# A change to a kernel

A Trainium2 kernel in raw Bass. Each change is traced through the code before it is run; then its result is given, and at the end why.

## The inputs

From the reference program:

~~~python
D_MODEL = 1024
BATCH = 1
SEQ = 256
DEPTH = 1
CHUNK = 64
CONV_WIDTH = 1024
CONV_K = 3
SSM_WIDTH = 512
SSM_GROUP = 16
SSM_GROUPS = SSM_WIDTH // SSM_GROUP
SSM_STATE = 64
DT_MIN = 1e-3
DT_MAX = 1e-1
N_BRANCHES = 2
IN_COLS = 3 * CONV_WIDTH + SSM_WIDTH + N_BRANCHES * D_MODEL
N_EXPERT_GROUPS = 4
EXPERTS_PER_GROUP = 8
N_EXPERTS = N_EXPERT_GROUPS * EXPERTS_PER_GROUP
EXPERT_FF = 512
TOP_K_INNER = 2
EPS = 1e-6
kernel_name = "hybrid_conv_s5_hiermoe_block"
_drawn_inputs = setup_inputs
def setup_inputs(seed: int = 0) -> dict:
    key = jax.random.key(seed)
    ks = jax.random.split(key, 24)
    f32 = jnp.float32
    nrm = lambda k, shape, scale: jax.random.normal(k, shape, f32) * scale
    L_, D = DEPTH, D_MODEL
    G, N, H = SSM_GROUPS, SSM_STATE, SSM_GROUP
    return {
        "x": nrm(ks[0], (BATCH, SEQ, D), 1.0),
        "norm_mix": 1.0 + nrm(ks[1], (L_, D), 0.01),
        "w_in": nrm(ks[2], (L_, D, IN_COLS), D ** -0.5),
        "conv_w": nrm(ks[3], (L_, CONV_K, 1, CONV_WIDTH), CONV_K ** -0.5),
        "conv_b": nrm(ks[4], (L_, CONV_WIDTH), 0.01),
        "w_conv_out": nrm(ks[5], (L_, CONV_WIDTH, D), CONV_WIDTH ** -0.5),
        "ssm_a_re": -0.5 + nrm(ks[6], (L_, G, N), 0.01),
        "ssm_a_im": jnp.pi * jnp.arange(N, dtype=f32)[None, None, :] + nrm(ks[7], (L_, G, N), 0.01),
        "ssm_log_dt": jax.random.uniform(ks[8], (L_, G), f32, math.log(DT_MIN), math.log(DT_MAX)),
        "ssm_b_re": nrm(ks[9], (L_, G, N, H), (2 * H) ** -0.5),
        "ssm_b_im": nrm(ks[10], (L_, G, N, H), (2 * H) ** -0.5),
        "ssm_c_re": nrm(ks[11], (L_, G, H, N), (2 * N) ** -0.5),
        "ssm_c_im": nrm(ks[12], (L_, G, H, N), (2 * N) ** -0.5),
        "ssm_d": nrm(ks[13], (L_, SSM_WIDTH), 1.0),
        "w_glu_a": nrm(ks[14], (L_, SSM_WIDTH, D), SSM_WIDTH ** -0.5),
        "w_glu_b": nrm(ks[15], (L_, SSM_WIDTH, D), SSM_WIDTH ** -0.5),
        "gate_bias": nrm(ks[16], (L_, N_BRANCHES, D), 0.01),
        "w_o": nrm(ks[17], (L_, D, D), D ** -0.5),
        "norm_ffn": 1.0 + nrm(ks[18], (L_, D), 0.01),
        "w_route_group": nrm(ks[19], (L_, D, N_EXPERT_GROUPS), D ** -0.5),
        "b_route_group": nrm(ks[20], (L_, N_EXPERT_GROUPS), 0.01),
        "w_route_expert": nrm(ks[21], (L_, D, N_EXPERTS), D ** -0.5),
        "b_route_expert": nrm(ks[22], (L_, N_EXPERTS), 0.01),
        "w_gate": nrm(jax.random.fold_in(ks[23], 0), (L_, N_EXPERTS, D, EXPERT_FF), D ** -0.5),
        "w_up": nrm(jax.random.fold_in(ks[23], 1), (L_, N_EXPERTS, D, EXPERT_FF), D ** -0.5),
        "w_down": nrm(jax.random.fold_in(ks[23], 2), (L_, N_EXPERTS, EXPERT_FF, D), EXPERT_FF ** -0.5),
        "norm_final": 1.0 + nrm(jax.random.fold_in(ks[23], 3), (D,), 0.01),
    }
def setup_inputs(seed=0):
    import zlib
    import numpy as np
    out = dict(_drawn_inputs(seed))
    spreads = {}
    factors = {'conv_b': 3.541,
     'ssm_a_re': 64.0,
     'ssm_log_dt': 16.452,
     'ssm_b_re': 25.32,
     'ssm_b_im': 17.075,
     'ssm_c_im': 12.059,
     'gate_bias': 8.0,
     'norm_ffn': 2.712,
     'b_route_group': 3.612,
     'b_route_expert': 8.0,
     'norm_final': 34.49,
     'ssm_a_im': 4.196,
     'ssm_c_re': 8.0}
    for name, (base, spread) in spreads.items():
        noise = np.random.default_rng([zlib.crc32(name.encode()), seed]).standard_normal(out[name].shape)
        drawn = base * np.exp(spread * noise) if base else spread * noise
        out[name] = __import__('jax').numpy.asarray(drawn.astype(out[name].dtype))
    for name, factor in factors.items():
        out[name] = (out[name] * factor).astype(out[name].dtype)
    return out
~~~

## The kernel

This version passes the check below. Parts that the changes do not touch are left out, as marked.

~~~python
from contextlib import ExitStack
import concourse.bass as bass
from concourse import mybir
D = 1024
T = 256
P = 128
KD = D // P
TB = T // P
SSM = 512
YB = SSM // P
GROUPS, STATE, GH = 32, 64, 16
ST = GROUPS * STATE // P
NEG, EG, NE = 4, 8, 32
FF = 512
KF = FF // P
EPS = 1e-6
UNIT = 4096
RING = 8
MIX_RING = 7
MIX_UNITS = 17
SLOTS = 32
PACK = P // SLOTS
PACKS = NE // PACK
PACK_UNITS = 12
ROUNDS = T // SLOTS
def expert_units_in_order():
    units = [(0, "pair", w) for w in range(8)] + [(0, "rows", c) for c in range(KF)]
    for pk in range(1, PACKS):
        units += [(pk, what, e) for what in ("gate", "up") for e in range(PACK)]
        if pk < PACKS - 1:
            units += [(pk, "down", e) for e in range(PACK)]
    last = PACKS - 1
    return units + [(last, "rows", c) for c in range(KF - 1)] + [(last, "half", h) for h in range(2)]
# ... lines 34 to 36 left out
PI_HI, PI_MID = 6.28125, 0.0019350051879882812
PI_LO = TWO_PI - PI_HI - PI_MID
ROUNDER = 12582912.0
# ... lines 40 to 48 stand in the diff
GATE_LAG = 2
def mixer_schedule():
    mains = []
# ... lines 52 to 58 left out
    mains += [("co", n) for n in range(KD)]
    order, step = [], 0
    for g, main in enumerate(mains):
        order.append(main)
        while step < ST + S5_LAG and g == 4 + step * 9 // 4:
            order.append(("s5", step))
# ... lines 65 to 72 stand in the diff
    bf16 = mybir.dt.bfloat16
    ALU = mybir.AluOpType
    ACT = mybir.ActivationFunctionType
# ... lines 76 to 78 left out
    with ctx:
        def sb(name, shape, dt=f32):
            return ctx.enter_context(nc.sbuf_tensor(name, shape, dt))
# ... lines 82 to 90 stand in the diff
        dt_t = sb("dt_t", [P, ST])
        eul = sb("eul", [P, ST])
        par_i = sb("par_i", [P, 1], i32)
        par = sb("par", [P, 2])
        ptmp = sb("ptmp", [P, 2, ST, 8])
        stat = sb("stat", [P, 12])
        halfneg = sb("halfneg", [P, 2])
        minus_one = sb("minus_one", [P, TB])
        wr = sb("wr", [P, KD, NEG + NE])
        br = sb("br", [P, NEG + NE])
        rs = sb("rs", [P, 16, TB])
        from_end = sb("from_end", [P, NE])
        slot_no = sb("slot_no", [P, SLOTS])
        member = sb("member", [P, TB, NE], bf16)
        upper16 = sb("upper16", [P, P], bf16)
        ones16 = sb("ones16", [P, P], bf16)
        cnt_f = sb("cnt_f", [P, 1])
        most = sb("most", [P, 1], i32)
        def region(name, n):
            flat = sb(name, [P, n])
            def view(at, *shape):
                size = 1
                for d in shape:
# ... lines 114 to 138 left out
        bld = z_region(0, 2, ST, GH)
        btmp = z_region(512, 4, ST, GH)
        cld = z_region(1536, 2, YB, STATE)
# ... lines 142 to 156 left out
        gate = conv_region(6 * T + 4, 2, T)
        rt = conv_region(0, TB, 12, NE)
        lg = rt[:, :, 2:4, :].rearrange("p b i n -> p b (i n)")[:, :, 0:N_LOGITS]
        lgT = conv_region(768, T)[0:N_LOGITS, :]
        sel = conv_region(768, TB, PACK, SLOTS)
        wsel = conv_region(1024, TB, PACK, SLOTS)
        wselT = conv_region(1280, TB, P)
        weight = conv_region(1536, TB, NE)
        rank = conv_region(1600, TB, NE)
        over_no = conv_region(1664, SLOTS)
        s5_region = region("s5_region", UNIT)
        BT = s5_region(0, YB, 2, P)
        CT = s5_region(1024, 2, YB, P)
        sprod = s5_region(2048, 2, 2, T)
        lowT = s5_region(3072, 2, ST, 16)
        highT = s5_region(3584, 2, ST, 16)
        extra1 = s5_region(0, UNIT)
        rot_region = region("rot_region", UNIT)
        rot = rot_region(0, 2, 2, 4, T)
        extra0 = rot_region(0, UNIT)
        bank = [ctx.enter_context(nc.psum_tensor(f"bank{i}", [P, 512], f32)) for i in range(8)]
        loaded = [sem(f"loaded{i}") for i in range(RING)]
        extra_in = [sem(f"extra_in{i}") for i in range(3)]
# ... lines 180 to 187 stand in the diff
        ffn_in = sem("ffn_in")
        fin_in = sem("fin_in")
        consts = sem("consts")
        pool_step = sem("pool_step")
        act_step = sem("act_step")
        dve_step = sem("dve_step")
        sumsq = sem("sumsq")
# ... lines 195 to 202 stand in the diff
        hT_dve = sem("hT_dve")
        u_psum = sem("u_psum")
        u_ready = sem("u_ready")
# ... lines 206 to 279 left out
        SLOT_ORDER = [RING, RING + 1] + [(MIX_UNITS + i) % MIX_RING for i in range(MIX_RING - 1)] + [MIX_RING, (MIX_UNITS - 1) % MIX_RING, RING + 2]
        slots = [(ring[:, i, :], loaded[i]) for i in range(RING)]
        slots += list(zip((extra0, extra1, extra2), extra_in))
        def slot_of(v):
            return SLOT_ORDER[v % len(SLOT_ORDER)]
        def units_before(pk, what=None):
            return sum(p < pk or (p == pk and what is not None and w in what) for p, w, _ in UNITS)
# ... lines 287 to 293 stand in the diff
            eng.wait_ge(loaded[u % MIX_RING], 16 * transfers_to(u % MIX_RING, range(u + 1)))
        def w8(u):
            return mix_slot(u).rearrange("p (k n) -> p k n", k=KD)
        def w4(u):
            return mix_slot(u).rearrange("p (k n) -> p k n", k=4)
        U_U, U_PARTS, U_CO, U_GLU, U_WO = 0, {"x": 1, "b": 2, "c": 3, "ga": 4, "gb": 5}, 11, (13, 15), (14, 16)
        def glu_half(u):
            return mix_slot(u).rearrange("p (i k n) -> p i k n", i=2, k=4)
# ... lines 302 to 307 left out
        def scaled_half(b, h):
            half = slice(512 * h, 512 * h + 512)
            return (h2[:, b, :, 64 * h:64 * h + 64].rearrange("p k q -> p q k"),
                    x_sb[:, b, half].rearrange("p (q k) -> p q k", k=KD),
                    g_ffn[:, half].rearrange("p (q k) -> p q k", k=KD))
        GATHER_PARTS, GATHER_BANKS = ((0, 1), (2, 3, 4), (5, 6, 7)), (4, 6, 7)
        def gathered(part):
            ks = GATHER_PARTS[part]
            return (xT[:, ks[0]:ks[-1] + 1, :],
                    bank[GATHER_BANKS[part]][:, 0:len(ks) * P].rearrange("p (k s) -> p k s", k=len(ks)))
# ... lines 318 to 380 stand in the diff
                    sp.wait_ge(residual_psum, 1)
                    sp.wait_ge(h2_ready, TB)
                elif slot_of(v) == MIX_RING:
# ... lines 384 to 390 stand in the diff
                        with sp.Fori(0, PACKS) as it:
                            base = ((rnd - 1) * PACKS + it + 1) * PACK_UNITS
                            sp.wait_ge(over_units, base)
                            for w in range(PACK_UNITS):
                                e = w % PACK
                                view, landed = ((gate_v, over_gate), (up_v, over_up), (down_v, over_down))[w // PACK]
                                if w == 2 * PACK:
                                    sp.wait_ge(over_units, base + PACK)
                                sp.dma_start(slots[w % (2 * PACK)][0].rearrange("p (e n) -> p e n", e=1),
                                             view[:, bass.ds(it * PACK + e, 1), :]).then_inc(landed, 16)
            sp.wait_ge(s_ready, ST)
            sp.wait_ge(q_used, ST)
            before_last = units_before(PACKS - 1)
            for v in range(before_last):
                load_expert_unit(v)
            sp.wait_ge(most_ready, 1)
            most_r = sp.value_load(most[0:1, 0:1], min_val=0, max_val=T)
            with sp.If(most_r > SLOTS):
                sp.wait_ge(expert_units, before_last)
                over_load()
                sp.wait_ge(over_done, 1)
            for v in range(before_last, len(UNITS)):
                load_expert_unit(v)
            for b in range(TB):
                sp.wait_ge(out_dve, b + 1)
                sp.wait_ge(out_act, b + 1)
                sp.dma_start(out[0, b * P:(b + 1) * P, :], o_sb[:, b, :]).then_inc(stored, 16)
            sp.wait_ge(stored, 16 * TB)
        @block.gpsimd
        def _(pool):
# ... lines 421 to 427 left out
            nc.gpsimd.memset(eul[:], EULER)
            nc.gpsimd.memset(ones[:], 1.0)
# ... lines 430 to 436 left out
            link(nc.gpsimd.memset(ident[:], 0.0))
            nc.gpsimd.affine_select(out=ident[:], in_=ident[:], compare_op=ALU.not_equal, fill=1.0, base=0,
                                    pattern=[[-1, P]], channel_multiplier=1).then_inc(consts, 1)
            nc.gpsimd.affine_select(out=upper16[:], in_=ones[:], compare_op=ALU.is_gt, fill=0.0, base=0,
                                    pattern=[[1, P]], channel_multiplier=-1)
            nc.gpsimd.iota(from_end[:], pattern=[[-1, NE]], base=NE, channel_multiplier=0,
                           allow_small_or_imprecise_dtypes=True)
            nc.gpsimd.iota(slot_no[:], pattern=[[1, SLOTS]], base=0, channel_multiplier=0,
                           allow_small_or_imprecise_dtypes=True).then_inc(slots_moved, 1)
# ... lines 446 to 453 stand in the diff
                s, sp = s_sb[:, t % 4], sprod[:, t % 2]
                pool.wait_ge(q_ready, t + 1)
                nc.gpsimd.tensor_tensor(s[:, 0, :], s[:, 0, :], sp[:, 1, :], ALU.subtract)
                nc.gpsimd.tensor_tensor(s[:, 1, :], s[:, 1, :], sp[:, 0, :], ALU.add).then_inc(s_ready, 1)
            for t in range(ST):
                state_sums(t)
            def route_weights():
# ... lines 461 to 464 left out
                link(nc.gpsimd.tensor_tensor(rs[:, 13, :], rs[:, 12, :], minus_one[:], ALU.pow))
                link(nc.gpsimd.tensor_tensor(rs[:, 14, :], rs[:, 13, :], rs[:, 9, :], ALU.mult))
                pool.wait_ge(member_ready, 1)
                nc.gpsimd.tensor_tensor(rt[:, :, 9, :], rt[:, :, 7, :], rs[:, 13, :].unsqueeze(2).to_broadcast([P, TB, NE]), ALU.mult)
                link(nc.gpsimd.tensor_tensor(rt[:, :, 10, :], rt[:, :, 8, :], rs[:, 14, :].unsqueeze(2).to_broadcast([P, TB, NE]), ALU.mult))
# ... lines 470 to 475 left out
            nc.gpsimd.tensor_tensor(stat[:, 4:6], stat[:, 2:4], halfneg[:], ALU.pow).then_inc(rstd, 1)
            route_weights()
            for b in range(TB):
                pool.wait_ge(meansq, 3 + b)
                nc.gpsimd.tensor_tensor(stat[:, 4 + b:5 + b], stat[:, 2 + b:3 + b], halfneg[:, 0:1], ALU.pow).then_inc(rstd, 1)
        @block.scalar
        def _(act):
# ... lines 483 to 487 left out
            for b in range(TB):
                act.dma_start(x_sb[:, b, :], x_in[0, b * P:(b + 1) * P, :]).then_inc(x_in_s[b], 16)
            for b in range(TB):
                act.wait_ge(x_in_s[b], 16)
# ... lines 492 to 510 stand in the diff
            for n in range(YB):
                act.wait_ge(u_psum, n - n % 2 + 2)
                nc.scalar.activation(uT[:, n, :], psum_half(4 + n), ACT.Copy).then_inc(u_ready, 1)
            act.wait_ge(bt_psum, 1)
            for i in range(2):
                ins = nc.scalar.activation(BT[:, :, i, :], bank[4 + i][:].rearrange("p (b n) -> p b n", b=YB), ACT.Copy)
            ins.then_inc(bt_ready, 1)
            def main(what, n):
                if what == "x":
# ... lines 520 to 522 left out
                    nc.scalar.activation(xs[:, n % 2, :], bank[2 * (n % 2)][:, 0:T], ACT.Copy).then_inc(xs_ready, 1)
                elif what == "ga":
                    act.wait_ge(ga_psum, n + 1)
                    nc.scalar.activation(mixed[:, n, :], bank[gate_bank("ga", n)][:, 0:T], ACT.Sigmoid,
                                         bias=cols[:, R_GATEB + n:R_GATEB + n + 1]).then_inc(ga_ready, 1)
                elif what == "gb":
                    act.wait_ge(gb_psum, n + 1)
                    nc.scalar.activation(gate_b[:, n, :], bank[gate_bank("gb", n)][:, 0:T], ACT.Sigmoid,
                                         bias=cols[:, R_GATEB + KD + n:R_GATEB + KD + n + 1]).then_inc(gb_ready, 1)
# ... lines 532 to 541 left out
            act.wait_ge(s_ready, ST)
            act.wait_ge(rot_ready, YB)
            for b in range(TB):
                act.dma_start(x_sb[:, b, :], x_in[0, b * P:(b + 1) * P, :]).then_inc(x_in_s[b], 16)
            act.dma_start(g_ffn, norm_ffn.to_broadcast([P, D])).then_inc(ffn_in, 16)
            for n in range(KD):
# ... lines 548 to 550 left out
                nc.scalar.activation(gate[:, n % 2, :], bank[2 * (n % 2)][:, 0:T], ACT.Sigmoid).then_inc(glu_sig, 1)
            act.wait_ge(glu_psum, 2 * KD)
            act.dma_start(g_fin, norm_final.unsqueeze(0).to_broadcast([P, D])).then_inc(fin_in, 16)
# ... lines 554 to 557 left out
            for k in EVEN_BANKS:
                act.wait_ge(h2T_psum, k - k % 2 + 2)
                nc.scalar.activation(hT[:, k, :], psum_half(8 + k), ACT.Copy).then_inc(hT_act, 1)
            act.wait_ge(h2T_psum, KD)
            act.wait_ge(rstd, 2)
            for b in range(TB):
                nc.scalar.activation(h2[:, b], h2[:, b], ACT.Copy, scale=stat[:, 4 + b:5 + b]).then_inc(h2_ready, 1)
# ... lines 565 to 571 left out
            def expert_pack(o, done, gate_used):
                for part in range(2):
                    if part == 1:
                        act.wait_ge(wselT_psum[o], done)
                        nc.scalar.activation(wselT, bank[5][:, 0:TB * P].rearrange("p (b t) -> p b t", b=TB),
                                             ACT.Copy).then_inc(wselT_ready[o], 1)
                    act.wait_ge(gather_psum[o], done * 3 - 2 + part)
                    nc.scalar.activation(*gathered(part), ACT.Copy).then_inc(xT_act[o], 1)
# ... lines 580 to 582 left out
                nc.scalar.activation(actT, bank[4][:].rearrange("p (c s) -> p c s", c=KF),
                                     ACT.Copy).then_inc(actT_ready[o], 1)
                act.wait_ge(down_psum[o], done * 2 - 1)
                nc.scalar.activation(y_sb[:, 0:512], bank[6][:], ACT.Copy).then_inc(y_act[o], 1)
# ... lines 587 to 612 left out
            for b in range(TB):
                act.wait_ge(rstd, 3 + b)
                nc.scalar.activation(o_sb[:, b, 0:512], o_sb[:, b, 0:512], ACT.Copy, scale=stat[:, 4 + b:5 + b]).then_inc(out_act, 1)
        @block.vector
        def _(dve):
# ... lines 618 to 623 left out
            def mean_square():
                V.tensor_scalar(stat[:, 2:4], stat[:, 0:2], 1.0 / D, EPS, ALU.mult, ALU.add).then_inc(meansq, 1)
            def row_mean(b):
                link(V.tensor_tensor(stat[:, b:b + 1], stat[:, 6 + 2 * b:7 + 2 * b], stat[:, 7 + 2 * b:8 + 2 * b], ALU.add))
                V.tensor_scalar(stat[:, 2 + b:3 + b], stat[:, b:b + 1], 1.0 / D, EPS, ALU.mult, ALU.add).then_inc(meansq, 1)
            dve.wait_ge(sumsq, 2)
            mean_square()
# ... lines 631 to 637 stand in the diff
                return s5c[:, i, :]
            V.tensor_tensor(c(1), are, dt_t[:], ALU.mult).then_inc(expo_ready, 1)
            link(V.tensor_tensor(c(3), aim, dt_t[:], ALU.mult))
            link(V.tensor_scalar(c(7), c(3), 1.0 / TWO_PI, ROUNDER, ALU.mult, ALU.add))
            link(V.tensor_scalar(c(7), c(7), ROUNDER, None, ALU.subtract))
            for part in (PI_HI, PI_MID, PI_LO):
                link(V.scalar_tensor_tensor(c(3), c(7), -part, c(3), ALU.mult, ALU.add))
            V.tensor_scalar(c(4), c(3), PI_CLAMP, -PI_CLAMP, ALU.min, ALU.max).then_inc(angle_ready, 1)
            for k in ODD_BANKS:
                dve.wait_ge(hT_psum, k - k % 2 + 2)
                V.tensor_scalar(hT[:, k, :], psum_half(8 + k), cols[:, R_GMIX + k:R_GMIX + k + 1], None, ALU.mult)\
                    .then_inc(hT_dve, 1)
            dve.wait_ge(consts, 2)
# ... lines 651 to 657 stand in the diff
            ins.then_inc(zc_ready, 1)
            link(V.tensor_tensor(c(8), are, are, ALU.mult))
            link(V.tensor_tensor(c(9), aim, aim, ALU.mult))
# ... lines 661 to 671 left out
            link(V.tensor_tensor(c(12), c(12), c(13), ALU.add))
            link(V.tensor_tensor(c(14), c(12), c(9), ALU.mult))
            V.tensor_tensor(c(12), c(11), are, ALU.mult)
# ... lines 675 to 681 stand in the diff
            V.tensor_tensor(btmp[:, 1], bld[:, 1], ki, ALU.mult)
            V.tensor_tensor(btmp[:, 2], bld[:, 1], kr, ALU.mult)
            link(V.tensor_tensor(btmp[:, 3], bld[:, 0], ki, ALU.mult))
            for g in range(2):
                h = slice(64 * g, 64 * g + 64)
                V.tensor_tensor(zb[h, 0, :, GH * g:GH * g + GH], btmp[h, 0], btmp[h, 1], ALU.subtract)
                ins = V.tensor_tensor(zb[h, 1, :, GH * g:GH * g + GH], btmp[h, 2], btmp[h, 3], ALU.add)
# ... lines 689 to 691 left out
            for tbl, first in ((lowT, None), (highT, lowT)):
                if first is None:
                    V.tensor_copy(power(0, 1, tbl), c(6).unsqueeze(2))
                    link(V.tensor_copy(power(1, 1, tbl), c(5).unsqueeze(2)))
                else:
                    r8, i8 = power(0, 8, first), power(1, 8, first)
# ... lines 698 to 819 left out
            def per_token(ap, n):
                return ap.unsqueeze(2).to_broadcast([P, TB, n])
            def rcol(i, n=NE):
                return rt[:, :, i, 0:n]
            def first_of(values, best, n, tmp):
                for b in range(TB):
                    ins = V.scalar_tensor_tensor(tmp[:, b], values[:, b], rs[:, best, b:b + 1], from_end[:, NE - n:], ALU.is_equal, ALU.mult)
                link(ins)
                link(V.tensor_reduce(rs[:, 15, :], tmp, AX.X, ALU.max))
            def first_match(hot, values, best, n, tmp):
                first_of(values, best, n, tmp)
                link(V.tensor_tensor(hot, tmp, per_token(rs[:, 15, :], n), ALU.is_equal))
# ... lines 832 to 838 stand in the diff
                r = stat[:, 4 + b:5 + b]
                ins = V.scalar_tensor_tensor(lg[:, b, :], logits[:, b, :], r, br[:], ALU.mult, ALU.add)
            link(ins)
            link(V.tensor_reduce(rs[:, 0, :], lg[:, :, 0:NEG], AX.X, ALU.max))
            V.tensor_tensor(rcol(0, NEG), lg[:, :, 0:NEG], per_token(rs[:, 0, :], NEG), ALU.subtract).then_inc(expin_ready, 1)
            first_of(lg[:, :, 0:NEG], 0, NEG, rcol(5, NEG))
            for b in range(TB):
                ins = V.tensor_scalar(rt[:, b, 4, 0:NEG], rt[:, b, 5, 0:NEG], rs[:, 15, b:b + 1], MASKED, ALU.not_equal, ALU.mult)
            link(ins)
            for b in range(TB):
                ins = V.tensor_tensor(rt[:, b, 6, :].rearrange("p (g e) -> p g e", g=NEG),
                                      lg[:, b, NEG:].rearrange("p (g e) -> p g e", g=NEG),
                                      rt[:, b, 4, 0:NEG].unsqueeze(2).to_broadcast([P, NEG, EG]), ALU.add)
            link(ins)
            link(V.tensor_reduce(rs[:, 1, :], rcol(6), AX.X, ALU.max))
            first_match(rcol(7), rcol(6), 1, NE, rcol(9))
# ... lines 855 to 857 left out
            first_match(rcol(8), rcol(6), 2, NE, rcol(9))
            V.tensor_tensor(member[:], rcol(7), rcol(8), ALU.add).then_inc(member_ready, 1)
            dve.wait_ge(exp_ready, 1)
            V.tensor_reduce(rs[:, 11, :], rcol(1, NEG), AX.X, ALU.add).then_inc(group_sum, 1)
# ... lines 862 to 864 left out
            V.tensor_tensor(rank, rcol(11), bank[5][:, 0:2 * NE].rearrange("p (b n) -> p b n", b=TB), ALU.add).then_inc(rank_ready, 1)
            link(V.tensor_reduce(cnt_f[:], bank[5][:, 2 * NE:3 * NE], AX.X, ALU.max))
            V.tensor_copy(most[:], cnt_f[:]).then_inc(most_ready, 1)
            def expert_pack(o, done, number, rank_of, weight_of):
                shape = [P, TB, PACK, SLOTS]
                V.tensor_tensor(sel, number.unsqueeze(1).unsqueeze(1).to_broadcast(shape),
                                rank_of.unsqueeze(3).to_broadcast(shape), ALU.is_equal).then_inc(sel_ready[o], 1)
                dve.wait_ge(sel_ready[o], done)
                V.tensor_tensor(wsel, sel, weight_of.unsqueeze(3).to_broadcast(shape), ALU.mult).then_inc(wsel_ready[o], 1)
# ... lines 874 to 877 left out
                V.tensor_tensor(act_sb.rearrange("p c q -> p q c"),
                                silu.rearrange("p (q c) -> p q c", c=KF),
                                bank[5][:].rearrange("p (q c) -> p q c", c=KF), ALU.mult).then_inc(act_ready[o], 1)
                dve.wait_ge(down_psum[o], done * 2)
                V.tensor_copy(y_sb[:, 512:D], bank[7][:]).then_inc(y_dve[o], 1)
            def main_pack(pk):
                experts = slice(pk * PACK, (pk + 1) * PACK)
# ... lines 885 to 889 left out
            def over_experts():
                V.tensor_scalar(over_no, slot_no[:], float(SLOTS), None, ALU.add).then_inc(over_slots, 1)
                with dve.Fori(1, ROUNDS) as rnd:
                    with dve.If(most_r > rnd * SLOTS):
                        with dve.Fori(0, PACKS) as it:
                            dve.wait_ge(over_slots, rnd)
                            experts = bass.ds(it * PACK, PACK)
# ... lines 897 to 906 left out
            def times_gain(b, h):
                half = slice(512 * h, 512 * h + 512)
                V.tensor_tensor(o_sb[:, b, half], bank[2 * b + h][:], g_fin[:, half], ALU.mult).then_inc(fg_ready, 1)
# ... lines 910 to 918 left out
            V.scalar_tensor_tensor(o_sb[:, 0, 512:D], bank[1][:], stat[:, 4:5], g_fin[:, 512:D],
# ... lines 920 to 923 left out
            V.tensor_scalar(o_sb[:, 1, 512:D], o_sb[:, 1, 512:D], stat[:, 5:6], None, ALU.mult).then_inc(out_dve, 1)
        @block.tensor
        def _(pe):
            pe.sem_inc(over_units, PACK_UNITS)
            MM = nc.tensor.matmul
            def keep_clock(to, n):
                for _ in range(n):
# ... lines 931 to 940 stand in the diff
                    ins = nc.tensor.transpose(psum_half(8 + k)[:, b * P:(b + 1) * P], xn[:, b, k * P:(k + 1) * P], ident[:])
                    if b == TB - 1:
                        ins.then_inc(hT_psum, 1)
            owed = [0]
            def project(dst, w, n, rhs, done, kn=KD, arrives=None):
                for k in range(kn):
                    if arrives is not None:
                        pe.wait_ge(arrives, k + 1)
                    ins = MM(dst, w[:, k, n * P:(n + 1) * P], rhs[:, k, :], start=k == 0, stop=k == kn - 1)
# ... lines 950 to 952 left out
                return ins.then_inc(done, 1)
            mix_loaded(pe, U_U)
            for i, k in enumerate(EVEN_BANKS + ODD_BANKS):
# ... lines 956 to 964 stand in the diff
            pe.wait_ge(zb_ready, 1)
            for i in range(2):
                for b in range(YB):
                    ins = nc.tensor.transpose(bank[4 + i][:, b * P:(b + 1) * P],
                                              zb[:, i, 4 * b:4 * b + 4, :].rearrange("p t h -> p (t h)"), ident[:])
            ins.then_inc(bt_psum, 1)
            pe.wait_ge(zc_ready, 1)
            for i in range(2):
                for b in range(YB):
                    ins = nc.tensor.transpose(bank[6 + i][:, b * P:(b + 1) * P],
                                              zc[:, i, b].rearrange("p g n -> p (g n)"), ident[:])
            ins.then_inc(bt_psum, 1)
            def main(what, n):
                if what == "co":
# ... lines 979 to 987 left out
                        owed[0] += 1
                    return
# ... lines 990 to 997 stand in the diff
                        pe.wait_ge(gb_ready, n - 1 - GATE_LAG)
                    dst, done = bank[s][:, 0:T], xbc_psum
                elif what == "b":
                    dst, done = bank[s + 1][:, 0:T], xbc_psum
                elif what == "c":
                    dst, done = bank[s + 1][:, T:2 * T], xbc_psum
                elif what == "ga":
# ... lines 1005 to 1009 left out
                    dst, done = bank[gate_bank(what, n)][:, 0:T], ga_psum
                else:
# ... lines 1012 to 1015 left out
                    dst, done = bank[gate_bank(what, n)][:, 0:T], gb_psum
                if (what, n) == ("x", 1):
                    pe.wait_ge(u_ready, YB)
# ... lines 1019 to 1022 left out
            def s5(t):
                if t < ST and t % 2 == 0:
                    b, q = t // 4, t % 4
                    if t == 0:
                        pe.wait_ge(bt_ready, 1)
                        pe.wait_ge(u_ready, YB)
# ... lines 1029 to 1061 left out
            pe.wait_ge(y_ready, YB)
            for n in range(KD):
# ... lines 1064 to 1067 left out
                mix_loaded(pe, U_GLU[n // 4])
                for i in range(2):
                    project(bank[2 * (n % 2) + i][:, 0:T], glu_half(U_GLU[n // 4])[:, i], n % 4, yT, glu_psum, YB)
# ... lines 1071 to 1082 left out
            for b in range(TB):
                pe.wait_ge(xg_pool, b + 1)
                pe.wait_ge(xg_dve, b + 1)
                for k in range(KD):
                    if b == 0 and k % 2 == 0:
                        pe.wait_ge(x2_ready, k // 2 + 1)
# ... lines 1089 to 1095 stand in the diff
                else:
                    pe.wait_ge(hT_dve, 4 + ODD_BANKS.index(k) + 1)
                ins = MM(bank[4][0:N_LOGITS, 0:T], wr[:, k, :], hT[:, k, :], start=k == 0, stop=k == KD - 1)
            ins.then_inc(lgT_psum, 1)
            for b in range(TB):
                for h in range(2):
                    ins = MM(bank[2 * b + h][:], ident[:], x_sb[:, b, 512 * h:512 * h + 512], start=True, stop=True)
                    if (b, h) == (0, 0):
                        pe.wait_ge(lgT_ready, 1)
                        for c in range(TB):
                            ins = nc.tensor.transpose(bank[4][:, T + c * N_LOGITS:T + (c + 1) * N_LOGITS],
                                                      lgT[:, c * P:(c + 1) * P], ident[0:N_LOGITS, 0:N_LOGITS])
                        ins.then_inc(logits_psum, 1)
            ins.then_inc(residual_psum, 1)
            keep_clock(7, 14)
            pe.wait_ge(member_ready, 1)
            MM(bank[5][:, 0:NE], upper16[:], member[:, 0, :], start=True, stop=True)
            MM(bank[5][:, NE:2 * NE], ones16[:], member[:, 0, :], start=True, stop=False)
            MM(bank[5][:, NE:2 * NE], upper16[:], member[:, 1, :], start=False, stop=True)
            MM(bank[5][:, 2 * NE:3 * NE], ones16[:], member[:, 0, :], start=True, stop=False)
            MM(bank[5][:, 2 * NE:3 * NE], ones16[:], member[:, 1, :], start=False, stop=True).then_inc(rank_psum, 1)
            keep_clock(7, 7)
            def expert_view(slot, n):
                return slots[slot][0][:, 0:PACK * n].rearrange("p (e n) -> p e n", e=PACK)
            def expert_loaded(v):
                slot = slot_of(v)
                uses = transfers_to(slot, range(MIX_UNITS)) + sum(slot_of(w) == slot for w in range(v + 1))
                pe.wait_ge(slots[slot][1], uses * 16)
# ... lines 1124 to 1126 left out
            def gather(o, ks):
                for k in ks:
                    part = GATHER_PARTS.index(next(p for p in GATHER_PARTS if k in p))
# ... lines 1130 to 1174 left out
            def whole_pack(o, done, units, loaded_of, with_down=True):
# ... lines 1176 to 1179 left out
                for i in range(2):
                    whole_gate_up(o, done, 4 + i, loaded_of(i))
                    pe.wait_ge(up_psum[o], done * 2 - 1 + i)
                    pe.sem_inc(units, PACK)
                turn_act(o, done)
                if with_down:
                    whole_down(o, done, loaded_of(2))
                    pe.wait_ge(down_psum[o], done * 2)
                    pe.sem_inc(units, PACK)
# ... lines 1189 to 1229 left out
            def last_down():
                first = units_before(PACKS - 1, ("gate", "up"))
# ... lines 1232 to 1241 left out
            def main_loaded(pk):
                def of(i):
                    first = units_before(pk) + PACK * i
                    return [slots[expert_loaded(first + e)][0] for e in range(PACK)]
                return of
            def over_experts():
                with pe.Fori(1, ROUNDS) as rnd:
                    with pe.If(most_r > rnd * SLOTS):
                        with pe.Fori(0, PACKS) as it:
                            done = (rnd - 1) * PACKS + it + 1
                            def of(i):
                                pe.wait_ge((over_gate, over_up, over_down)[i], done * (16 * PACK))
                                return [slots[(i * PACK + e) % (2 * PACK)][0] for e in range(PACK)]
# ... lines 1255 to 1257 left out
            for pk in range(1, PACKS - 1):
                whole_pack(0, pk + 1, expert_units, main_loaded(pk))
            pe.wait_ge(most_ready, 1)
            most_r = pe.value_load(most[0:1, 0:1], min_val=0, max_val=T)
            with pe.If(most_r > SLOTS):
                over_experts()
                pe.sem_inc(over_done, 1)
# ... lines 1265 to 1282 stand in the diff
    block_kernel(nc, *args)
    r = run_bass_kernel_spmd(nc, [arrays], core_ids=[0])
    return r.results[0]["out_dram"]
~~~

## The check

Each version is built for the chip and then run in the instruction-level simulator with its race detector on. The run must end, and the outputs must be finite and agree with the reference within bounds. A version can fail by a data race, a semaphore race, a deadlock, NaN or inf, wrong values, a read of memory that it has not written, or a refusal by the build. The simulator fills memory that was never written with NaN and refuses most reads of bytes that still belong to an earlier tile.

## Change 1, to the kernel above

~~~diff
--- before.py
+++ after.py
@@ -40,9 +40,7 @@
 PI_CLAMP = 3.1415925
 EULER = 2.718281828459045
 MASKED = -1.0e30
-R_GMIX, R_ARE, R_AIM, FIRST_ROWS = 0, 8, 24, slice(0, 40)
-R_CONVW, R_CONVB, R_GATEB, R_SSMD, LATER_ROWS = 64, 88, 96, 112, slice(64, 116)
-N_ROWS = 116
+R_GMIX, R_ARE, R_AIM, R_LOGDT, R_CONVW, R_CONVB, R_GATEB, R_SSMD, N_COLS = 0, 8, 24, 40, 56, 80, 88, 104, 108
 EVEN_BANKS, ODD_BANKS = (0, 1, 4, 5), (2, 3, 6, 7)
 N_LOGITS = NEG + NE
 S5_LAG = 2
@@ -65,8 +63,7 @@
             step += 1
     assert step == ST + S5_LAG
     return order
-def block_kernel(nc, x_in, norm_mix, w_in, conv_w, conv_b, w_conv_out, a_re, a_im, log_dt, b_re, b_im,
-                 c_re, c_im, ssm_d, w_glu_a, w_glu_b, gate_bias, w_o, norm_ffn, w_rg, b_rg, w_re, b_re_,
+def block_kernel(nc, x_in, columns, mix, s5_b, s5_c, norm_ffn, route_w, route_b, first, last_rows, last_halves,
                  w_gate, w_up, w_down, norm_final, out):
     f32 = mybir.dt.float32
     i32 = mybir.dt.int32
@@ -82,9 +79,7 @@
         def sem(name):
             return ctx.enter_context(nc.semaphore(name))
         ring = sb("ring", [P, RING, UNIT])
-        rows = sb("rows", [N_ROWS, P])
-        cols = sb("cols", [P, 128])
-        logdt_row = sb("logdt_row", [1, GROUPS])
+        cols = sb("cols", [P, N_COLS])
         ident = sb("ident", [P, P])
         ones = sb("ones", [P, P])
         s5c = sb("s5c", [P, 16, ST])
@@ -180,8 +175,7 @@
         units_used = sem("units_used")
         expert_units = sem("expert_units")
         x_in_s = [sem(f"x_in{i}") for i in range(TB)]
-        rows_in = sem("rows_in")
-        later_rows_in = sem("later_rows_in")
+        cols_in = sem("cols_in")
         b_in = sem("b_in")
         c_in = sem("c_in")
         route_in = sem("route_in")
@@ -195,8 +189,6 @@
         meansq = sem("meansq")
         rstd = sem("rstd")
         xn_ready = sem("xn_ready")
-        cols_psum = sem("cols_psum")
-        cols_ready = sem("cols_ready")
         dt_ready = sem("dt_ready")
         hT_psum = sem("hT_psum")
         hT_act = sem("hT_act")
@@ -287,7 +279,7 @@
         def mix_slot(u):
             return ring[:, u % MIX_RING, :]
         def transfers_to(slot, units):
-            return sum(2 if u in U_GLU else 1 for u in units if u % MIX_RING == slot)
+            return sum(u % MIX_RING == slot for u in units)
         def last_mix_unit(slot):
             return max(u for u in range(MIX_UNITS) if u % MIX_RING == slot)
         def mix_loaded(eng, u):
@@ -318,63 +310,32 @@
         block = ctx.enter_context(nc.Block())
         @block.sync
         def _(sp):
-            def in_cols(c0):
-                return w_in[0].rearrange("(k p) n -> p k n", p=P)[:, :, c0:c0 + 512]
-            first_cols = [0, D, 2 * D, 3 * D + SSM, 3 * D + SSM + D]
-            parts = [in_cols(c0 + half * 512) for half in range(2) for c0 in first_cols]
-            co = w_conv_out[0].rearrange("(k p) n -> p k n", p=P)
-            wo = w_o[0].rearrange("(k p) n -> p k n", p=P)
-            sources = [in_cols(3 * D)] + parts + [co[:, :, 0:512], co[:, :, 512:D]]
-            glu = [w[0].rearrange("(k p) n -> p k n", p=P) for w in (w_glu_b, w_glu_a)]
-            for h in range(2):
-                sources += [[w[:, :, 512 * h:512 * h + 512] for w in glu], wo[:, 4 * h:4 * h + 4, :]]
-            assert len(sources) == MIX_UNITS
-            def load_rows(vectors, landed):
-                for r, n, src in vectors:
-                    sp.dma_start(rows[r:r + n, :], src.rearrange("(r c) -> r c", c=P)).then_inc(landed, 16)
-            load_rows(((R_GMIX, KD, norm_mix[0]), (R_ARE, ST, a_re[0].rearrange("g n -> (g n)")),
-                       (R_AIM, ST, a_im[0].rearrange("g n -> (g n)"))), rows_in)
-            sp.dma_start(logdt_row[:], log_dt[0:1, :]).then_inc(rows_in, 16)
-            for u, src in enumerate(sources):
+            sp.dma_start(cols[:], columns[:]).then_inc(cols_in, 16)
+            for u in range(MIX_UNITS):
                 if u == 1:
-                    load_rows(((R_CONVW, 3 * KD, conv_w[0].rearrange("a b c -> (a b c)")), (R_CONVB, KD, conv_b[0]),
-                               (R_GATEB, 2 * KD, gate_bias[0].rearrange("a c -> (a c)")),
-                               (R_SSMD, YB, ssm_d[0])), later_rows_in)
-                    for i, part in enumerate((b_re, b_im)):
-                        sp.dma_start(bld[:, i], part[0].rearrange("(t g) n h -> (g n) t h", g=2)).then_inc(b_in, 16)
-                    for i, part in enumerate((c_re, c_im)):
-                        sp.dma_start(cld[:, i], part[0].rearrange("(b g) h n -> (g h) b n", g=8)).then_inc(c_in, 16)
+                    sp.dma_start(bld.rearrange("p i t h -> p (i t h)"), s5_b[:]).then_inc(b_in, 16)
+                    sp.dma_start(cld.rearrange("p i b n -> p (i b n)"), s5_c[:]).then_inc(c_in, 16)
                 if u == 5:
-                    sp.dma_start(wr[:, :, 0:NEG], w_rg[0].rearrange("(p k) n -> p k n", p=P)).then_inc(route_in, 16)
-                    sp.dma_start(wr[:, :, NEG:], w_re[0].rearrange("(p k) n -> p k n", p=P)).then_inc(route_in, 16)
-                    sp.dma_start(br[:, 0:NEG], b_rg.to_broadcast([P, NEG])).then_inc(route_in, 16)
-                    sp.dma_start(br[:, NEG:], b_re_.to_broadcast([P, NE])).then_inc(route_in, 16)
+                    sp.dma_start(wr.rearrange("p k n -> p (k n)"), route_w[:]).then_inc(route_in, 16)
+                    sp.dma_start(br[:], route_b[:]).then_inc(route_in, 16)
                 if u >= MIX_RING:
                     sp.wait_ge(units_used, u - MIX_RING + 1)
-                if u in U_GLU:
-                    for i in range(2):
-                        sp.dma_start(glu_half(u)[:, i], src[i]).then_inc(loaded[u % MIX_RING], 16)
-                else:
-                    sp.dma_start(mix_slot(u).rearrange("p (k n) -> p k n", k=src.shape[1]), src).then_inc(loaded[u % MIX_RING], 16)
+                sp.dma_start(mix_slot(u), mix[u]).then_inc(loaded[u % MIX_RING], 16)
             gate_v = w_gate[0].rearrange("e (p k) n -> p e (k n)", p=P)
             up_v = w_up[0].rearrange("e (p k) n -> p e (k n)", p=P)
             down_v = w_down[0].rearrange("e (p c) n -> p e (c n)", p=P)
-            half_v = w_down[0].rearrange("e (p c) n -> p e c n", p=P)
             def expert_source(pk, what, part):
-                experts = slice(pk * PACK, (pk + 1) * PACK)
                 if what == "pair":
-                    view = gate_v if part % 2 == 0 else up_v
-                    return view[:, experts, (part // 2) * 1024:(part // 2 + 1) * 1024]
+                    return first[part]
                 if what == "rows":
-                    return down_v[:, experts, part * D:(part + 1) * D]
+                    return first[8 + part] if pk == 0 else last_rows[part]
                 if what == "half":
-                    return half_v[:, experts, KF - 1, 512 * part:512 * part + 512]
+                    return last_halves[part]
                 view = {"gate": gate_v, "up": up_v, "down": down_v}[what]
-                return view[:, pk * PACK + part:pk * PACK + part + 1, :]
+                return view[:, pk * PACK + part, :]
             def load_expert_unit(v):
                 dst, landed = slots[slot_of(v)]
                 src = expert_source(*UNITS[v])
-                e, n = src.shape[1], src.shape[2]
                 if v >= len(SLOT_ORDER):
                     sp.wait_ge(expert_units, v - len(SLOT_ORDER) + 1)
                 elif slot_of(v) == RING + 2:
@@ -384,7 +345,7 @@
                     sp.wait_ge(mixed_ready, KD)
                 elif slot_of(v) < RING:
                     sp.wait_ge(units_used, last_mix_unit(slot_of(v)) + 1)
-                sp.dma_start(dst[:, 0:e * n].rearrange("p (e n) -> p e n", e=e), src).then_inc(landed, 16)
+                sp.dma_start(dst[:, 0:src.shape[1]], src).then_inc(landed, 16)
             def over_load():
                 with sp.Fori(1, ROUNDS) as rnd:
                     with sp.If(most_r > rnd * SLOTS):
@@ -446,8 +407,8 @@
             nc.gpsimd.iota(par_i[:], pattern=[[0, 1]], base=0, channel_multiplier=1).then_inc(consts, 1)
             pool.wait_ge(meansq, 1)
             nc.gpsimd.tensor_tensor(stat[:, 4:6], stat[:, 2:4], halfneg[:], ALU.pow).then_inc(rstd, 1)
-            pool.wait_ge(cols_ready, 2)
-            nc.gpsimd.tensor_tensor(dt_t[:], eul[:], s5c[:, 0, :], ALU.pow).then_inc(dt_ready, 1)
+            pool.wait_ge(cols_in, 16)
+            nc.gpsimd.tensor_tensor(dt_t[:], eul[:], cols[:, R_LOGDT:R_LOGDT + ST], ALU.pow).then_inc(dt_ready, 1)
             pool.wait_ge(expo_ready, 1)
             nc.gpsimd.tensor_tensor(s5c[:, 2, :], eul[:], s5c[:, 1, :], ALU.pow).then_inc(rho_ready, 1)
             def state_sums(t):
@@ -492,19 +453,11 @@
                 if b:
                     act.wait_ge(sumsq, b)
                 nc.scalar.activation(hT[:, 0:4, :].rearrange("p k t -> p (k t)"), x_sb[:, b, :], ACT.Square, accum_out=stat[:, b:b + 1]).then_inc(sumsq, 1)
-            act.wait_ge(cols_psum, 1)
-            nc.scalar.activation(cols[:, FIRST_ROWS], bank[0][:, FIRST_ROWS], ACT.Copy).then_inc(cols_ready, 1)
-            for g in range(2):
-                ins = nc.scalar.activation(s5c[64 * g:64 * g + 64, 0, :],
-                                           bank[0][64 * g:64 * g + 64, 128 + g:128 + GROUPS:2], ACT.Copy)
-            ins.then_inc(cols_ready, 1)
-            act.wait_ge(cols_ready, 2)
+            act.wait_ge(cols_in, 16)
             for k in EVEN_BANKS:
                 act.wait_ge(hT_psum, k - k % 2 + 2)
                 nc.scalar.activation(hT[:, k, :], psum_half(8 + k), ACT.Copy,
                                      scale=cols[:, R_GMIX + k:R_GMIX + k + 1]).then_inc(hT_act, 1)
-            act.wait_ge(cols_psum, 2)
-            nc.scalar.activation(cols[:, LATER_ROWS], bank[0][:, LATER_ROWS], ACT.Copy).then_inc(cols_ready, 1)
             act.wait_ge(angle_ready, 1)
             nc.scalar.activation(s5c[:, 5, :], s5c[:, 4, :], ACT.Sin)
             nc.scalar.activation(s5c[:, 6, :], s5c[:, 4, :], ACT.Sin, scale=0.5).then_inc(sines_ready, 1)
@@ -631,7 +584,7 @@
             dve.wait_ge(rstd, 1)
             for b in range(TB):
                 V.tensor_scalar(xn[:, b, :], x_sb[:, b, :], stat[:, 4 + b:5 + b], None, ALU.mult).then_inc(xn_ready, 1)
-            dve.wait_ge(cols_ready, 2)
+            dve.wait_ge(cols_in, 16)
             dve.wait_ge(dt_ready, 1)
             are, aim = cols[:, R_ARE:R_ARE + ST], cols[:, R_AIM:R_AIM + ST]
             def c(i):
@@ -651,7 +604,7 @@
             link(V.tensor_scalar(par_i[:], par_i[:], 4, 1, ALU.logical_shift_right, ALU.bitwise_and))
             link(V.tensor_copy(par[:, 1:2], par_i[:]))
             link(V.tensor_scalar(par[:, 0:1], par[:, 1:2], -1.0, 1.0, ALU.mult, ALU.add))
-            dve.wait_ge(c_in, 32)
+            dve.wait_ge(c_in, 16)
             for i in range(2):
                 for g in range(2):
                     ins = V.tensor_scalar(zc[:, i, :, g, :], cld[:, i], par[:, g:g + 1], None, ALU.mult)
@@ -675,7 +628,7 @@
             link(V.tensor_tensor(c(13), c(10), aim, ALU.mult))
             link(V.tensor_tensor(c(12), c(12), c(13), ALU.subtract))
             link(V.tensor_tensor(c(15), c(12), c(9), ALU.mult))
-            dve.wait_ge(b_in, 32)
+            dve.wait_ge(b_in, 16)
             kr = c(14).unsqueeze(2).to_broadcast([P, ST, GH])
             ki = c(15).unsqueeze(2).to_broadcast([P, ST, GH])
             V.tensor_tensor(btmp[:, 0], bld[:, 0], kr, ALU.mult)
@@ -832,7 +785,7 @@
             dve.wait_ge(lgT_psum, 1)
             V.tensor_copy(lgT, bank[4][0:N_LOGITS, 0:T]).then_inc(lgT_ready, 1)
             dve.wait_ge(logits_psum, 1)
-            dve.wait_ge(route_in, 64)
+            dve.wait_ge(route_in, 32)
             logits = bank[4][:, T:T + TB * N_LOGITS].rearrange("p (b n) -> p b n", b=TB)
             dve.wait_ge(rstd, 2)
             for b in range(TB):
@@ -931,10 +884,7 @@
                     MM(bank[to][:, 0:P], ident[:], ident[:], start=True, stop=True)
             pe.wait_ge(consts, 1)
             keep_clock(1, 7)
-            pe.wait_ge(rows_in, 16 * 4)
-            nc.tensor.transpose(bank[0][:, FIRST_ROWS], rows[FIRST_ROWS, :], ident[FIRST_ROWS, FIRST_ROWS])
-            MM(bank[0][:, 128:128 + GROUPS], ones[0:1, :], logdt_row[:], start=True, stop=True).then_inc(cols_psum, 1)
-            keep_clock(1, 4)
+            keep_clock(1, 7)
             for b in range(TB):
                 pe.wait_ge(xn_ready, b + 1)
                 for k in range(KD):
@@ -956,9 +906,6 @@
                 pe.wait_ge(*((hT_act, i + 1) if i < 4 else (hT_dve, i - 3)))
                 ins = MM(psum_half(4), w8(U_U)[:, k, 0:P], hT[:, k, :], start=i == 0, stop=i == KD - 1)
             ins.then_inc(u_psum, 1)
-            pe.wait_ge(later_rows_in, 16 * 4)
-            pe.wait_ge(cols_ready, 2)
-            nc.tensor.transpose(bank[0][:, LATER_ROWS], rows[LATER_ROWS, :], ident[LATER_ROWS, LATER_ROWS]).then_inc(cols_psum, 1)
             for n in range(1, YB):
                 project(psum_half(4 + n), w8(U_U), n, hT, u_psum)
             owed[0] += 1
@@ -990,8 +937,6 @@
                 unit = U_PARTS[what] + 5 * (n // 4)
                 s = 2 * (n % 2)
                 if what == "x":
-                    if n == 0:
-                        pe.wait_ge(cols_ready, 3)
                     if n >= 2:
                         pe.wait_ge(z_ready, n - 1)
                     if n >= 2 + GATE_LAG:
@@ -1089,7 +1034,7 @@
                     ins = nc.tensor.transpose(psum_half(8 + k)[:, b * P:(b + 1) * P], h2[:, b, k, :], ident[:])
                     if b == TB - 1:
                         ins.then_inc(h2T_psum, 1)
-            pe.wait_ge(route_in, 64)
+            pe.wait_ge(route_in, 32)
             for k in range(KD):
                 if k in EVEN_BANKS:
                     pe.wait_ge(hT_act, 4 + max(2, EVEN_BANKS.index(k) + 1))
@@ -1265,18 +1210,53 @@
             whole_pack(0, PACKS, expert_units, main_loaded(PACKS - 1), with_down=False)
             last_down()
             combine(0, PACKS, last=True)
-_INS = ["x", "norm_mix", "w_in", "conv_w", "conv_b", "w_conv_out", "ssm_a_re", "ssm_a_im", "ssm_log_dt",
-        "ssm_b_re", "ssm_b_im", "ssm_c_re", "ssm_c_im", "ssm_d", "w_glu_a", "w_glu_b", "gate_bias", "w_o",
-        "norm_ffn", "w_route_group", "b_route_group", "w_route_expert", "b_route_expert", "w_gate", "w_up",
-        "w_down", "norm_final"]
+def in_tiles(w, tiles, columns):
+    return w.reshape(tiles, P, columns).transpose(1, 0, 2).reshape(P, tiles * columns)
+def laid_out(inputs):
+    import numpy as np
+    one = {name: np.asarray(a)[0] if name not in ("norm_final",) else np.asarray(a) for name, a in inputs.items()}
+    def column(vector):
+        return vector.reshape(-1, P).T
+    log_dt = np.repeat(one["ssm_log_dt"].reshape(ST, 2).T, STATE, axis=0)
+    columns = np.concatenate([column(one["norm_mix"]), column(one["ssm_a_re"]), column(one["ssm_a_im"]), log_dt,
+                              column(one["conv_w"]), column(one["conv_b"]), column(one["gate_bias"]),
+                              column(one["ssm_d"])], axis=1)
+    def in_part(c0):
+        return in_tiles(one["w_in"][:, c0:c0 + 512], KD, 512)
+    def conv_out(h):
+        return in_tiles(one["w_conv_out"][:, 512 * h:512 * h + 512], KD, 512)
+    def glu(h):
+        return np.concatenate([in_tiles(one[w][:, 512 * h:512 * h + 512], YB, 512) for w in ("w_glu_b", "w_glu_a")], axis=1)
+    def out_rows(h):
+        return in_tiles(one["w_o"][512 * h:512 * h + 512], 4, D)
+    parts = [0, D, 2 * D, 3 * D + SSM, 3 * D + SSM + D]
+    mix = np.stack([in_part(3 * D)] + [in_part(c0 + 512 * half) for half in range(2) for c0 in parts]
+                   + [conv_out(0), conv_out(1), glu(0), out_rows(0), glu(1), out_rows(1)])
+    s5_b = np.stack([one[b].reshape(ST, P, GH).transpose(1, 0, 2) for b in ("ssm_b_re", "ssm_b_im")], axis=1)
+    s5_c = np.stack([one[c].reshape(YB, P, STATE).transpose(1, 0, 2) for c in ("ssm_c_re", "ssm_c_im")], axis=1)
+    route_w = np.concatenate([one["w_route_group"], one["w_route_expert"]], axis=1).reshape(P, KD * N_LOGITS)
+    route_b = np.tile(np.concatenate([one["b_route_group"], one["b_route_expert"]]), (P, 1))
+    def pack_of(name, pk, parts_of):
+        w = one[name][pk * PACK:(pk + 1) * PACK]
+        return w.reshape(PACK, P, parts_of, -1).transpose(2, 1, 0, 3)
+    gate, up = pack_of("w_gate", 0, 4), pack_of("w_up", 0, 4)
+    pairs = np.stack([gate, up], axis=1).reshape(8, P, UNIT)
+    first = np.concatenate([pairs, pack_of("w_down", 0, KF).reshape(KF, P, UNIT)])
+    last = pack_of("w_down", PACKS - 1, KF)
+    halves = last[KF - 1].reshape(P, PACK, 2, 512).transpose(2, 0, 1, 3)
+    return {"x": inputs["x"], "columns": columns, "mix": mix, "s5_b": s5_b.reshape(P, -1), "s5_c": s5_c.reshape(P, -1),
+            "norm_ffn": inputs["norm_ffn"], "route_w": route_w, "route_b": route_b, "first": first,
+            "last_rows": last[:KF - 1].reshape(KF - 1, P, UNIT), "last_halves": halves.reshape(2, P, UNIT // 2),
+            "w_gate": inputs["w_gate"], "w_up": inputs["w_up"], "w_down": inputs["w_down"],
+            "norm_final": inputs["norm_final"]}
 def kernel(**inputs):
     import numpy as np
     import concourse.bacc as bacc
     from concourse.bass_utils import run_bass_kernel_spmd
     nc = bacc.Bacc("TRN2", target_bir_lowering=False, num_devices=1, dynamic_dma_scratch_size=1024)
     arrays, args = {}, []
-    for name in _INS:
-        a = np.ascontiguousarray(inputs[name])
+    for name, laid in laid_out(inputs).items():
+        a = np.ascontiguousarray(laid)
         arrays[f"in_{name}"] = a
         args.append(nc.dram_tensor(f"in_{name}", a.shape, mybir.dt.from_np(a.dtype), kind="ExternalInput").ap())
     args.append(nc.dram_tensor("out_dram", (1, T, D), mybir.dt.float32, kind="ExternalOutput").ap())
~~~

### Trace

1. The hunks in order.
 - Constants: one column map R_GMIX..R_SSMD and N_COLS = 108.
 - Signature: 15 inputs plus `out`.
 - Buffers: `rows` and `logdt_row` go; `cols` becomes [P, 108].
 - Semaphores: `cols_in` replaces `rows_in` and `later_rows_in`; `cols_psum` and `cols_ready` go.
 - `transfers_to`: counts one DMA per unit.
 - Sync: packed DMAs into `cols`, `bld`, `cld`, `wr`, `br`, `ring` and the expert slots.
 - Pool: the dt power reads `cols[:, 40:56]` instead of `s5c[:, 0, :]`.
 - Scalar: the copies out of bank 0 go.
 - Vector: waits `cols_in` 16, `c_in` 16, `b_in` 16, `route_in` 32.
 - Tensor: the row transposes, the log-dt matmul and their waits go; keep_clock is 7 + 7.
 - Host: `laid_out` builds the arrays.

2. Do the column offsets agree with the concatenation? norm_mix gives 8 columns (0–7), a_re 16 (8–23), a_im 16 (24–39), log_dt 16 (40–55), conv_w 3072/128 = 24 (56–79), conv_b 8 (80–87), gate_bias 16 (88–103), ssm_d 4 (104–107). The total is 108. `vector.reshape(-1, P).T` puts element 128r+p at [p, r], which is what the transposed rows held. The old log_dt copy took column `128 + g` step 2 onto partitions 64g..64g+63, that is log_dt[2t+g]; `reshape(ST, 2).T` repeated 64 times on axis 0 gives the same. The values agree.

3. Who orders `cols` before its readers? One DMA increments `cols_in` by 16. The Trainium skill's DMA page says the data has all landed only at the full 16, because up to 16 engines post separately. Pool waits 16 before the power, Scalar before `scale=cols[...]`, Vector before `are, aim`. Later reads, such as `bias=cols[:, R_GATEB + n...]`, follow in those same streams. The old Tensor wait `cols_ready, 3`, which covered the later columns for everyone, is therefore replaced per engine. No other DMA uses that semaphore.

4. Which other orderings went with the removed waits?
 - Bank 0: main("x", 0) writes `bank[0][:, 0:T]`. The only earlier users of bank 0 in the printed lines were the removed transposes, matmul and Scalar copies. Nothing remains to protect.
 - hT: the Squares on Scalar write `hT[:, 0:4]`, and both engines overwrite it later. A Scalar copy waits `hT_psum`; Tensor increments that after `xn_ready`, which Vector signals only after `sumsq, 2` and `rstd`. Both Squares are done.
 - Tensor's U loop keeps its `hT_act`/`hT_dve` waits, so the bank 4–7 reuse for the zb and zc transposes still follows the last hT reads.
Each is closed by a printed wait.

5. Does Pool read `eul` too early? Its memset precedes `link(nc.gpsimd.memset(ident[:], 0.0))` in the stream. The power also follows `meansq, 1` and `cols_in`. The skill's warning about consecutive Pool instructions concerns partitions written by a different core; `memset(eul[:])` and the elementwise power use the same partitions on each core. `s5c[:, 0, :]` has lost its writer, and the only printed reader of it was that power. Lines 661–671 are partly left out, so no claim rests on them.

6. The keep_clock calls: 14 matmuls write `bank[1]` from `ident`, after `consts, 1`. Bank 1 is next written by main("b", 0), also Tensor, whose matmuls complete in program order per the skill. No other printed reader touches it before then, so the bank is safe.

7. Mix units: 1 + 10 + 2 + 4 = 17 = MIX_UNITS. Unit 0 is in_part(3072), shape [128, 4096], with element (p, k·512+n) = w_in[128k+p, 3072+n], matching `w8`. Unit 1 is column 0, unit 5 is 3D+SSM+D, unit 6 is 512, unit 10 ends the second half. Units 11 and 12 are conv_out; 13 and 15 are glu with `w_glu_b` first, as i = 0 was; 14 and 16 are 4 row tiles of w_o for `w4`. Order and widths match.

8. Semaphore counts for the ring. Unit 13 has slot 6, units 6 and 13, so `loaded[6]` reaches 32, and the wait is 16·2. Unit 15 has slot 1, units 1, 8, 15, giving 48. `expert_loaded` uses the same `transfers_to`, so slot 1's next wait is 64 after one expert load. Slot 7 and the extras start from 0. `units_used` gating is unchanged at u ≥ 7. The counts agree.

9. S5 inputs. Old b put group 2t+g at partition 64g+n; `reshape(16, 128, 16).transpose(1, 0, 2)` has the row index g·64+n within t, and stack axis 1 gives [P, 2, 16, 16] = 512 floats, as `bld`. Old c is "(b g) h n" with g = 8; `reshape(4, 128, 64)` has 16g+h within b, giving 512 floats. One DMA each, so 16 is the full count.

10. Routing: concatenated [1024, 36] reshaped to (128, 288) gives row 8p+k at [p, k], the old "(p k) n". Bias is tiled to [128, 36]. Two DMAs make 32, and both waiters, Vector and Tensor, ask for 32.

11. Expert units. First pack: gate (4, 1024, 512) → (4, 128, 4, 1024) → transposed [part, p, expert, 1024]; stacking gate and up on axis 1 and reshaping to (8, P, 4096) makes unit 2j gate and 2j+1 up, as `part % 2` did. Units 8–11 are the four down rows, index `8 + part`. A middle unit `view[:, pk*PACK+part, :]` is [128, 4096]. The last pack uses rows 0–2, then row 3 split to [2, P, 4·512]; `src.shape[1]` = 2048 fills `dst[:, 0:2048]`, the layout `expert_view(slot, 512)` names. No element moves.

12. Are names and arguments sound? The dict order from x to norm_final equals the signature. The loop variable `first` in Vector is local to that function; Sync never assigns it, so `first[part]` reaches the parameter. `rows`, `rows_in` and `cols_ready` have no remaining printed use. SBUF shrinks.

13. Forecast: no fault was met. The riskiest access is the reading of the later columns of `cols` now that Tensor's gate on bank 0 is gone; `wait_ge(cols_in, 16)` on Scalar, Vector and Pool closes it. What remains uncertain is only the left-out lines.

Verdict before the run: it passes the check (chance of passing: 90 in 100).

### Result

The version passed the check. It also gave the right result on a Trainium2 chip.

## Why change 1 passed

A near version deadlocked:

~~~text
DeadlockException: Deadlock detected!
simulate(): machine quiescent with 64 timeline(s) still parked — deadlock:
  core 0 I-1794: parked on SemWait { wait: SyncWait { sync_type: semaphore, id: 139, ant_name: Some("zb_ready"), wait_mode: sem_ge_imm, wait_value: Some(1), wait_reg: None }, receive_overhead_ns: 29 }
  core 0 I-1812: parked on Device
~~~

From that version to this one:

~~~diff
--- before.py
+++ after.py
@@ -605,5 +605,5 @@
             link(V.tensor_copy(par[:, 1:2], par_i[:]))
             link(V.tensor_scalar(par[:, 0:1], par[:, 1:2], -1.0, 1.0, ALU.mult, ALU.add))
-            dve.wait_ge(c_in, 32)
+            dve.wait_ge(c_in, 16)
             for i in range(2):
                 for g in range(2):
@@ -629,5 +629,5 @@
             link(V.tensor_tensor(c(12), c(12), c(13), ALU.subtract))
             link(V.tensor_tensor(c(15), c(12), c(9), ALU.mult))
-            dve.wait_ge(b_in, 32)
+            dve.wait_ge(b_in, 16)
             kr = c(14).unsqueeze(2).to_broadcast([P, ST, GH])
             ki = c(15).unsqueeze(2).to_broadcast([P, ST, GH])
~~~

The easiest place to break is the pair of Vector waits before the S5 work. The old Sync code started two DMAs on `b_in` and two on `c_in`, each with `.then_inc(..., 16)`, so both semaphores reached 32. The packed `s5_b` and `s5_c` arrive by one DMA each, so 16 is now the highest value either semaphore gets. `dve.wait_ge(c_in, 16)` and `dve.wait_ge(b_in, 16)` match that. By the Trainium skill's DMA page, the full 16 means that all data has landed, so they still guard `cld` and `bld`.

The near version kept 32 in both. In Vector's order `c_in` comes first, so Vector stopped there for ever, before `zc` and before the code that writes `zb`. Tensor gets past the U projection, because the `hT_dve` increments stand before that wait. It then parks at `pe.wait_ge(zb_ready, 1)`, the wait in the message. The message names this consequence and not the Vector wait. The deciding rule comes from the code: a threshold must not exceed the sum of the increments its semaphore can receive.

The trace in hindsight. The forecast was right. Step 9 decided it, with "One DMA each, so 16 is the full count": one DMA of 16 for each of `b_in` and `c_in`, with both Vector thresholds at 16. Recounted, 108 columns, 15 inputs, 17 mix units, 512 floats per partition in each S5 array and 32 for `route_in` all hold. Step 4's bank 4–7 claim rests on the left-out `psum_half`, and step 5 sets aside left-out lines. The pass in the simulator and the right result on the chip settle the doubt about left-out lines in step 13. That step called `cols` the riskiest access, while the near version shows the S5 counts break as readily.

To carry over. When a change merges several DMAs on one semaphore into one, recount the increments and check every wait on that semaphore. A threshold left at the old total parks its engine for ever, and the deadlock message may name only a later engine's wait.
